# A change to a kernel

A Trainium2 kernel in Tile for eight cores. Each change is traced through the code before it is run; then its result is given, and at the end why.

## The inputs

From the reference program:

~~~python
D_MODEL = 1024
BATCH = 1
SEQ = 512
DEPTH = 1
D_CONV = 1024
CONV_K = 31
D_RNN = 1280
LRU_HEADS = 16
LRU_BLOCK = D_RNN // LRU_HEADS
LRU_CONV_K = 4
LRU_C = 8.0
D_FF = ((int(math.ceil(8 * D_MODEL / 3)) + 255) // 256) * 256
IN_SPLITS = (2 * D_CONV, D_RNN, D_RNN, D_MODEL, D_MODEL)
D_IN = sum(IN_SPLITS)
EPS = 1e-6
kernel_name = "hybrid_conformer_conv_rglru_gated_block"
_drawn_inputs = setup_float32
def setup_float32(seed: int = 0) -> dict:
    key = jax.random.key(0)
    ks = jax.random.split(key, 32)
    f32 = jnp.float32
    L = DEPTH
    def nrm(k, shape, fan_in, scale=1.0):
        return jax.random.normal(k, shape, f32) * (scale * fan_in ** -0.5)
    def small(k, shape, s=0.02):
        return jax.random.normal(k, shape, f32) * s
    x = jax.random.normal(ks[0], (BATCH, SEQ, D_MODEL), f32)
    a0 = jax.random.uniform(ks[16], (L, D_RNN), f32, 0.9, 0.999)
    lru_lambda = jnp.log(a0) - jnp.log1p(-a0)
    return {
        "x": x,
        "norm1_g": 1.0 + small(ks[1], (L, D_MODEL)),
        "w_in": nrm(ks[2], (L, D_MODEL, D_IN), D_MODEL),
        "b_in": small(ks[3], (L, D_IN)),
        "conv_dw_w": nrm(ks[4], (L, CONV_K, D_CONV), CONV_K),
        "conv_dw_b": small(ks[5], (L, D_CONV)),
        "conv_ln_g": 1.0 + small(ks[6], (L, D_CONV)),
        "conv_ln_b": small(ks[7], (L, D_CONV)),
        "conv_w_out": nrm(ks[8], (L, D_CONV, D_MODEL), D_CONV),
        "conv_b_out": small(ks[9], (L, D_MODEL)),
        "lru_conv_w": nrm(ks[10], (L, LRU_CONV_K, D_RNN), LRU_CONV_K),
        "lru_conv_b": small(ks[11], (L, D_RNN)),
        "lru_wa": nrm(ks[12], (L, LRU_HEADS, LRU_BLOCK, LRU_BLOCK), LRU_BLOCK),
        "lru_ba": small(ks[13], (L, D_RNN)),
        "lru_wx": nrm(ks[14], (L, LRU_HEADS, LRU_BLOCK, LRU_BLOCK), LRU_BLOCK),
        "lru_bx": small(ks[15], (L, D_RNN)),
        "lru_lambda": lru_lambda,
        "lru_w_out": nrm(ks[17], (L, D_RNN, D_MODEL), D_RNN),
        "w_mix_out": nrm(ks[18], (L, D_MODEL, D_MODEL), D_MODEL),
        "norm2_g": 1.0 + small(ks[19], (L, D_MODEL)),
        "ffn_w1": nrm(ks[20], (L, D_MODEL, D_FF), D_MODEL),
        "ffn_w3": nrm(ks[21], (L, D_MODEL, D_FF), D_MODEL),
        "ffn_w2": nrm(ks[22], (L, D_FF, D_MODEL), D_FF),
        "norm_f_g": 1.0 + small(ks[23], (D_MODEL,)),
    }
def setup_float32(seed=0):
    import zlib
    import numpy as np
    out = dict(_drawn_inputs(seed))
    spreads = {}
    factors = {'norm1_g': 5.179,
     'b_in': 2.971,
     'conv_dw_b': 16.362,
     'conv_ln_g': 40.078,
     'conv_ln_b': 42.212,
     'conv_b_out': 30.379,
     'lru_conv_b': 11.073,
     'lru_ba': 41.321,
     'lru_bx': 35.742,
     'norm2_g': 16.303,
     'norm_f_g': 24.489}
    for name, (base, spread) in spreads.items():
        noise = np.random.default_rng([zlib.crc32(name.encode()), seed]).standard_normal(out[name].shape)
        drawn = base * np.exp(spread * noise) if base else spread * noise
        out[name] = __import__('jax').numpy.asarray(drawn.astype(out[name].dtype))
    for name, factor in factors.items():
        out[name] = (out[name] * factor).astype(out[name].dtype)
    return out
def setup_inputs():
    return {k: jnp.asarray(v).astype(jnp.bfloat16) for k, v in setup_float32(0).items()}
~~~

## The kernel

This version passes the check below. Lines that stand in the diff are not repeated here, as marked.

~~~python
from concourse import bass, mybir
from concourse.masks import make_identity
AF = mybir.ActivationFunctionType
ALU = mybir.AluOpType
BF = mybir.dt.bfloat16
F32 = mybir.dt.float32
EIGHT = ("core_a", "core_b", "hbm")
GROUPS = [list(range(8))]
EPS = 1e-6
def input_shard_spec():
    return {
        "conv_dw_w": (None, None, EIGHT),
        "conv_dw_b": (None, EIGHT),
        "lru_conv_w": (None, None, EIGHT),
        "lru_conv_b": (None, EIGHT),
        "lru_wa": (None, EIGHT, None, None),
        "lru_wx": (None, EIGHT, None, None),
        "lru_ba": (None, EIGHT),
        "lru_bx": (None, EIGHT),
        "lru_lambda": (None, EIGHT),
        "ffn_w1": (None, None, EIGHT),
        "ffn_w3": (None, None, EIGHT),
        "ffn_w2": (None, EIGHT, None),
    }
def bc(ap, dim, n):
    a = ap.unsqueeze(dim)
    shape = list(a.shape)
    shape[dim] = n
    return a.broadcast_to(shape)
def kernel(tc, ins, outs):
    nc = tc.nc
    out = outs[0]
    from contextlib import ExitStack
# ... lines 34 to 44 stand in the diff
            return PS.tile(list(shape), dt, name="ps", tag="ps")
# ... lines 46 to 58 stand in the diff
        nsem = [0]
        def a2a(dst, src):
            s = cc.sems[nsem[0]]
            nsem[0] += 1
            inc = cc.remote_dma_broadcast_einops(dst, src, remote_sem=s, rearrange="R p S f -> S p R f")
            cc.wait_inc(s, inc, acquire=[dst])
        def ag(dst, src):
            s = cc.sems[nsem[0]]
# ... lines 67 to 96 stand in the diff
        mwv = ins["w_mix_out"][0].rearrange("(k p) c -> p k c", p=128)
# ... lines 98 to 108 stand in the diff
        for t, (o, n) in zip(w2, FT):
            nc.sync.dma_start(out=t[:], in_=ins["ffn_w2"][0, o:o + n, :])
        gF = sb([128, 512], BF, "gF")
        for h in range(2):
            nc.sync.dma_start(
# ... lines 114 to 153 stand in the diff
            c = sb([w, n], F32, name)
            nc.vector.tensor_copy(out=c[:], in_=t[:])
            return c
        ss = [sb([128, 1], F32, f"ss{i}") for i in range(4)]
# ... lines 158 to 214 stand in the diff
            in0=bc(sdel[:], 1, 32),
# ... lines 216 to 319 stand in the diff
        nc.vector.scalar_tensor_tensor(out=var[:], in0=ps_sq[:, 0:64], scalar=1.0 / 1024, in1=mu[:], op0=ALU.mult,
# ... lines 321 to 364 stand in the diff
        rstd = sb([128, 64], F32, "rstd")
# ... lines 366 to 428 stand in the diff
~~~

## The check

Each version is built for the chip and then run in the instruction-level simulator with its race detector on. The run must end, and the outputs must be finite and agree with the reference within bounds. A version can fail by a data race, a semaphore race, a deadlock, NaN or inf, wrong values, a read of memory that it has not written, or a refusal by the build. The simulator fills memory that was never written with NaN and refuses most reads of bytes that still belong to an earlier tile. Tile gives a tile its slot at its first write; tiles of one tag take their slots in the order in which the code first writes them, while other ready work may be reordered; a deadlock over slots is found when the kernel is built. The race detector takes semaphore waits and drains, with what follows from them, as order. Queue order serves between TensorE's matmuls and transposes, except in the row-tile case below; on another engine it does not order a compute instruction's write after an earlier compute instruction's read, whatever the distance. It also counts as data races, when nothing orders them, two engines on one PSUM bank and 32-partition quadrant, reads included; two matmuls from different row tiles of one tiling mode into one bank and quadrant; and two Pool instructions in which different Q7 cores both read or both write the same 16 partitions, the cores being counted from each operand's start partition. A wait on an engine's compute instruction covers its earlier compute instructions. Most reads of SBUF or PSUM bytes last written under another tensor's name are refused, padding included.

## Change 1, to the kernel above

~~~diff
--- before.py
+++ after.py
@@ -34,11 +34,15 @@
     with ExitStack() as es:
         es.enter_context(nc.allow_low_precision("bf16 activations"))
         es.enter_context(nc.allow_non_contiguous_dma("weight slices"))
+        es.enter_context(tc.manual_schedule(engines={mybir.EngineType.PE, mybir.EngineType.Activation}))
         P = es.enter_context(tc.sbuf_pool(name="sb", bufs=1))
         PS = es.enter_context(tc.psum_pool(name="ps", bufs=8))
-        reuse = dict(snd_f0="T", snd_f1="A", s1_0="junk0", s1_1="junk1", xc="x0", s1_2="x1", gel="x2", snd_h="x3",
-                     hs="w_rx", tha="w_a", snd_g="w_g", jo="hT0", snd_o="hT1", s3_0="hT2", s3_1="hT3", s3_2="hT4",
-                     fT0="hT5", fT1="hT6", fT2="hT7")
+        reuse = dict(hs="junk0", gel0="junk1", gel1="thg", snd_h0="s8a", snd_h1="s8b",
+                     xc="x0", xg="hT0", xn="hT1", un="hT2", ma="hT3", mb="hT4", squ="hT5", sqx="hT6", x2r="hT7",
+                     s1_0="x0", s1_1="x1", s1_2="x2", s3_0="hT0", s3_1="hT1", s3_2="hT2", sl_0="hT3", sl_1="hT4",
+                     sl_2="s8a", fT0="a_sb", fT1="u2", fT2="s8b", snd_f0="T0", snd_f1="T1", snd_f2="A0",
+                     jo="hT5", snd_o="hT1", th00="x0", th01="x1", th10="x2", th11="x3", tha="y0",
+                     snd_g="y1")
         def sb(shape, dt, name):
             return P.tile(shape, dt, name=name, tag=reuse.get(name, name))
         def ps(shape=(128, 512), dt=F32):
@@ -46,13 +50,14 @@
         def mm(o, l, r, start, stop, **kw):
             nc.tensor.matmul(o, lhsT=l, rhs=r, start=start, stop=stop, skip_group_check=True, **kw)
         rcv_g = sb([128, 8, 2, 64], BF, "rcv_g")
-        rcv_h = sb([80, 8, 2, 64], BF, "rcv_h")
+        rcv_h = [sb([80, 8, 64], BF, f"rcv_h{h}") for h in range(2)]
         rcv_u = sb([128, 8, 64], BF, "rcv_u")
-        rcv_x = [sb([128, 8, 4, 64], BF, f"rcv_x{i}") for i in range(2)]
+        rcv_x = [sb([128, 8, 2, 64], BF, f"rcv_x{i}") for i in range(4)]
         rcv_r = sb([128, 8, 64], F32, "rcv_r")
-        rcv_f = [sb([128, 8, 256], BF, f"rcv_f{i}") for i in range(2)]
-        rcv_o = sb([128, 8, 512], BF, "rcv_o")
-        shared = [rcv_g, rcv_h, rcv_u, *rcv_x, rcv_r, *rcv_f, rcv_o]
+        NP = ((0, 256), (256, 128), (384, 128))
+        rcv_f = [sb([128, 8, n], BF, f"rcv_f{i}") for i, (o, n) in enumerate(NP)]
+        rcv_o = [sb([128, 8, 256], BF, f"rcv_o{i}") for i in range(2)]
+        shared = [rcv_g, *rcv_h, rcv_u, *rcv_x, rcv_r, *rcv_f, *rcv_o]
         cc = es.enter_context(
             tc.collective(replica_groups=GROUPS, shared_outs=[t[:] for t in shared], sems=len(shared))
         )
@@ -67,30 +72,62 @@
             nsem[0] += 1
             inc = cc.remote_dma_broadcast_einops(dst, src, remote_sem=s, repeat="R p f -> S p R f")
             cc.wait_inc(s, inc, acquire=[dst])
-        pid = nc.sync.partition_id()
+        r1 = sb([8, 128], BF, "r1")
+        nc.scalar.dma_start(out=r1[:], in_=ins["norm1_g"][0].rearrange("(k p) -> k p", p=128))
+        rA = sb([14, 80], BF, "rA")
+        rB = sb([6, 80], BF, "rB")
+        nc.scalar.dma_start(out=rA[4:12, :], in_=ins["lru_conv_w"][0].rearrange("k (h p) -> (k h) p", p=80))
+        nc.scalar.dma_start(out=rA[12:14, :], in_=ins["lru_conv_b"][0].rearrange("(h p) -> h p", p=80))
+        rC = sb([34, 128], BF, "rC")
+        rD = sb([26, 128], BF, "rD")
         x_sb = [sb([128, 1024], BF, f"x{i}") for i in range(4)]
         for i in range(4):
             nc.sync.dma_start(out=x_sb[i][:], in_=ins["x"][0, i * 128:(i + 1) * 128, :])
-        w_in = ins["w_in"][0].rearrange("(k p) c -> p k c", p=128)
-        def win(off, per, name):
-            t = sb([128, 8, per], BF, name)
-            nc.sync.dma_start(out=t[:], in_=w_in[:, :, bass.ds(pid * per + off, per)])
-            return t
-        w_rx = win(2048, 160, "w_rx")
-        w_a = win(0, 128, "w_a")
-        w_g = win(1024, 128, "w_g")
+        ident = sb([128, 128], BF, "ident")
+        make_identity(nc, ident[:])
+        U = sb([128, 4, 540], BF, "U")
+        nc.gpsimd.memset(U[:, :, 0:32], 0.0)
+        zp = [sb([80, 515], BF, f"zp{h}") for h in range(2)]
+        for h in range(2):
+            nc.gpsimd.memset(zp[h][:, 0:3], 0.0)
+        pg = nc.gpsimd.partition_id()
+        b_in = ins["b_in"]
+        for j, c in ((0, 2048), (2, 3328)):
+            nc.gpsimd.dma_start(out=rA[j:j + 2, :],
+                                in_=b_in[0, bass.ds(pg * 160 + c, 160)].rearrange("(h p) -> h p", p=80))
+        for o, n in ((4, "lru_lambda"), (0, "lru_ba"), (2, "lru_bx")):
+            nc.gpsimd.dma_start(out=rB[o:o + 2, :], in_=ins[n][0].rearrange("(h p) -> h p", p=80))
         wab = [sb([80, 2, 80], BF, n) for n in ("lwa", "lwx")]
         for t, n in zip(wab, ("lru_wa", "lru_wx")):
             nc.gpsimd.dma_start(out=t[:], in_=ins[n][0].rearrange("h i j -> i h j"))
-        w_rg = win(3328, 160, "w_rg")
-        w_ga = win(4608, 128, "w_ga")
-        w_gb = win(5632, 128, "w_gb")
+        nc.gpsimd.dma_start(out=rC[0:31, :], in_=ins["conv_dw_w"][0])
+        nc.gpsimd.dma_start(out=rC[31:32, :], in_=ins["conv_dw_b"][:, :])
+        for j, c in ((32, 0), (33, 1024)):
+            nc.gpsimd.dma_start(out=rC[j:j + 1, :], in_=b_in[:, bass.ds(pg * 128 + c, 128)])
+        nc.gpsimd.dma_start(out=rD[0:2, :], in_=b_in[0, bass.ds(pg * 256 + 4608, 256)].rearrange("(b p) -> b p", p=128))
+        for o, n in ((2, "conv_ln_g"), (10, "conv_ln_b"), (18, "norm2_g")):
+            nc.gpsimd.dma_start(out=rD[o:o + 8, :], in_=ins[n][0].rearrange("(k p) -> k p", p=128))
+        pid = nc.sync.partition_id()
+        w_in = ins["w_in"][0].rearrange("(k p) c -> p k c", p=128)
+        def win(off, per, name, pieces):
+            t = sb([128, 8, per], BF, name)
+            n = 8 // pieces
+            for i in range(pieces):
+                nc.sync.dma_start(out=t[:, i * n:(i + 1) * n, :],
+                                  in_=w_in[:, i * n:(i + 1) * n, bass.ds(pid * per + off, per)])
+            return t
+        w_rx = win(2048, 160, "w_rx", 2)
+        w_a = win(0, 128, "w_a", 2)
+        w_g = win(1024, 128, "w_g", 2)
+        w_rg = win(3328, 160, "w_rg", 2)
+        w_gab = win(4608, 256, "w_gab", 2)
         x_own = sb([64, 1024], BF, "x_own")
         nc.sync.dma_start(out=x_own[:], in_=ins["x"][0, bass.ds(pid * 64, 64), :])
         lw = sb([80, 16, 1024], BF, "lw")
-        lwv = ins["lru_w_out"][0].rearrange("(h p) c -> p h c", p=80)
-        for i in range(4):
-            nc.sync.dma_start(out=lw[:, i * 4:(i + 1) * 4, :], in_=lwv[:, i * 4:(i + 1) * 4, :])
+        lwv = ins["lru_w_out"][0].rearrange("(r h p) c -> p h r c", p=80, h=2)
+        for h in range(2):
+            for i in range(2):
+                nc.sync.dma_start(out=lw[:, h * 8 + i * 4:h * 8 + i * 4 + 4, :], in_=lwv[:, h, i * 4:(i + 1) * 4, :])
         cw = sb([128, 8, 1024], BF, "cw")
         cwv = ins["conv_w_out"][0].rearrange("(k p) c -> p k c", p=128)
         mw = sb([128, 8, 1024], BF, "mw")
@@ -98,11 +135,13 @@
         for t, v in ((cw, cwv), (mw, mwv)):
             for i in range(4):
                 nc.sync.dma_start(out=t[:, i * 2:(i + 1) * 2, :], in_=v[:, i * 2:(i + 1) * 2, :])
+        bout = sb([1, 1024], BF, "bout")
+        nc.sync.dma_start(out=bout[:], in_=ins["conv_b_out"][:, :])
         w1 = sb([128, 8, 352], BF, "w1")
         w3 = sb([128, 8, 352], BF, "w3")
-        for t, n in ((w1, "ffn_w1"), (w3, "ffn_w3")):
-            v = ins[n][0].rearrange("(k p) c -> p k c", p=128)
-            for i in range(2):
+        for i in range(2):
+            for t, n in ((w1, "ffn_w1"), (w3, "ffn_w3")):
+                v = ins[n][0].rearrange("(k p) c -> p k c", p=128)
                 nc.sync.dma_start(out=t[:, i * 4:(i + 1) * 4, :], in_=v[:, i * 4:(i + 1) * 4, :])
         FT = ((0, 128), (128, 128), (256, 96))
         w2 = [sb([n, 1024], BF, f"w2_{i}") for i, (o, n) in enumerate(FT)]
@@ -114,40 +153,14 @@
                 out=gF[h * 64:(h + 1) * 64, :],
                 in_=bc(ins["norm_f_g"][h * 512:(h + 1) * 512], 0, 64),
             )
-        bout = sb([1, 1024], BF, "bout")
-        nc.sync.dma_start(out=bout[:], in_=ins["conv_b_out"][:, :])
-        pg = nc.gpsimd.partition_id()
-        r1 = sb([8, 128], BF, "r1")
-        nc.gpsimd.dma_start(out=r1[:], in_=ins["norm1_g"][0].rearrange("(k p) -> k p", p=128))
-        r80 = sb([20, 80], BF, "r80")
-        b_in = ins["b_in"][0]
-        nc.gpsimd.dma_start(out=r80[0:2, :], in_=b_in[bass.ds(pg * 160 + 2048, 160)].rearrange("(h p) -> h p", p=80))
-        nc.gpsimd.dma_start(out=r80[2:10, :], in_=ins["lru_conv_w"][0].rearrange("k (h p) -> (k h) p", p=80))
-        for o, n in ((10, "lru_conv_b"), (12, "lru_ba"), (14, "lru_bx"), (16, "lru_lambda")):
-            nc.gpsimd.dma_start(out=r80[o:o + 2, :], in_=ins[n][0].rearrange("(h p) -> h p", p=80))
-        nc.gpsimd.dma_start(out=r80[18:20, :], in_=b_in[bass.ds(pg * 160 + 3328, 160)].rearrange("(h p) -> h p", p=80))
-        r2 = sb([60, 128], BF, "r2")
-        nc.gpsimd.dma_start(out=r2[0:31, :], in_=ins["conv_dw_w"][0])
-        nc.gpsimd.dma_start(out=r2[31:32, :], in_=ins["conv_dw_b"][:, :])
-        for o, c in ((32, 0), (33, 1024), (34, 4608), (35, 5632)):
-            nc.gpsimd.dma_start(out=r2[o:o + 1, :], in_=b_in[bass.ds(pg * 128 + c, 128)].unsqueeze(0))
-        for o, n in ((36, "conv_ln_g"), (44, "conv_ln_b"), (52, "norm2_g")):
-            nc.gpsimd.dma_start(out=r2[o:o + 8, :], in_=ins[n][0].rearrange("(k p) -> k p", p=128))
-        ident = sb([128, 128], BF, "ident")
-        make_identity(nc, ident[:])
+        epst = sb([128, 1], F32, "epst")
+        nc.vector.memset(epst[:], EPS)
+        warm = sb([128, 1], F32, "warm")
+        nc.scalar.activation(out=warm[:], in_=epst[:], func=AF.Sqrt)
         ones = sb([128, 128], BF, "ones")
         nc.vector.memset(ones[:], 1.0)
-        epst = sb([128, 1], F32, "epst")
-        nc.vector.memset(epst[:], EPS)
         pairs = sb([128, 128], F32, "pairs")
-        for a in range(2):
-            nc.vector.tensor_copy(out=pairs[:, a * 64:(a + 1) * 64], in_=ident[:, 0:64])
-            nc.vector.tensor_tensor(out=pairs[:, a * 64:(a + 1) * 64], in0=pairs[:, a * 64:(a + 1) * 64],
-                                    in1=ident[:, 64:128], op=ALU.add)
         sdel = sb([128, 32], BF, "sdel")
-        nc.vector.tensor_tensor(out=sdel[:], in0=ident[:, 0:32], in1=ident[:, 32:64], op=ALU.add)
-        for j in (2, 3):
-            nc.vector.tensor_tensor(out=sdel[:], in0=sdel[:], in1=ident[:, j * 32:(j + 1) * 32], op=ALU.add)
         def turn(rows, n, w, name):
             t = ps((w, n), BF)
             nc.tensor.transpose(t[:], rows[:], ident[:n, :n])
@@ -158,57 +171,102 @@
         rs = [sb([128, 1], F32, f"rs{i}") for i in range(4)]
         dg = [sb([128, 128], BF, f"dg{i}") for i in range(4)]
         junk = [sb([128, 1024], BF, f"junk{i}") for i in range(2)]
+        nc.scalar.activation(out=junk[0][:], in_=x_sb[0][:], func=AF.Square, accum_out=ss[0][:])
+        nc.vector.scalar_tensor_tensor(out=junk[1][:], in0=x_sb[1][:], scalar=1.0, in1=x_sb[1][:],
+                                       op0=ALU.mult, op1=ALU.mult, accum_out=ss[1][:])
+        nc.scalar.activation(out=junk[0][:], in_=x_sb[2][:], func=AF.Square, accum_out=ss[2][:])
+        nc.vector.scalar_tensor_tensor(out=junk[1][:], in0=x_sb[3][:], scalar=1.0, in1=x_sb[3][:],
+                                       op0=ALU.mult, op1=ALU.mult, accum_out=ss[3][:])
+        g1 = turn(r1, 8, 128, "g1")
         for i in range(4):
-            if i % 2 == 0:
-                nc.scalar.activation(out=junk[0][:], in_=x_sb[i][:], func=AF.Square, accum_out=ss[i][:])
-            else:
-                nc.vector.scalar_tensor_tensor(out=junk[1][:], in0=x_sb[i][:], scalar=1.0, in1=x_sb[i][:],
-                                               op0=ALU.mult, op1=ALU.mult, accum_out=ss[i][:])
             nc.scalar.activation(out=ss[i][:], in_=ss[i][:], func=AF.Sqrt, scale=1.0 / 1024, bias=epst[:])
             nc.vector.reciprocal(out=rs[i][:], in_=ss[i][:])
             nc.vector.tensor_scalar(out=dg[i][:], in0=ident[:], scalar1=rs[i][:], scalar2=None, op0=ALU.mult)
-        g1 = turn(r1, 8, 128, "g1")
         hT = [sb([128, 512], BF, f"hT{k}") for k in range(8)]
+        cA = turn(rA, 14, 80, "cA")
+        for kk in range(2):
+            tk = [ps() for _ in range(4)]
+            for i in range(4):
+                for k in range(4):
+                    mm(tk[k][:, i * 128:(i + 1) * 128], x_sb[i][:, (kk * 4 + k) * 128:(kk * 4 + k + 1) * 128],
+                       dg[i][:], i == 0, True)
+            for k in range(4):
+                kx = kk * 4 + k
+                if k % 2 == 0:
+                    nc.scalar.activation(out=hT[kx][:], in_=tk[k][:], func=AF.Copy, scale=g1[:, kx:kx + 1])
+                else:
+                    nc.vector.tensor_scalar(out=hT[kx][:], in0=tk[k][:], scalar1=g1[:, kx:kx + 1], scalar2=None,
+                                            op0=ALU.mult)
+        d4 = sb([80, 8, 80], BF, "d4")
+        nc.gpsimd.tensor_tensor(out=d4[:], in0=bc(ident[:80, :80], 1, 8), in1=bc(cA[:, 4:12], 2, 80), op=ALU.mult)
+        def proj(w, c0, m):
+            t = ps()
+            for k in range(8):
+                mm(t[:m, :], w[:, k, c0:c0 + m], hT[k][:], k == 0, k == 7)
+            return t
+        trx = [ps(), ps()]
         for k in range(8):
-            t = ps()
-            for i in range(4):
-                mm(t[:, i * 128:(i + 1) * 128], x_sb[i][:, k * 128:(k + 1) * 128], dg[i][:], True, True)
-            if k % 2 == 0:
-                nc.scalar.activation(out=hT[k][:], in_=t[:], func=AF.Copy, scale=g1[:, k:k + 1])
-            else:
-                nc.vector.tensor_scalar(out=hT[k][:], in0=t[:], scalar1=g1[:, k:k + 1], scalar2=None, op0=ALU.mult)
-        c80 = turn(r80, 20, 80, "c80")
+            for h in range(2):
+                mm(trx[h][:80, :], w_rx[:, k, h * 80:h * 80 + 80], hT[k][:], k == 0, k == 7)
+        cB = turn(rB, 6, 80, "cB")
         hb = sb([80, 4], F32, "hb")
-        nc.vector.tensor_scalar(out=hb[:], in0=c80[:, 12:16], scalar1=0.5, scalar2=None, op0=ALU.mult)
-        sp = sb([80, 2], F32, "sp")
+        nc.vector.tensor_scalar(out=hb[:], in0=cB[:, 0:4], scalar1=0.5, scalar2=None, op0=ALU.mult)
+        sp4 = sb([80, 2], F32, "sp4")
         t1 = sb([80, 2], F32, "t1")
         t2 = sb([80, 2], F32, "t2")
-        lam = c80[:, 16:18]
+        lam = cB[:, 4:6]
         nc.vector.tensor_scalar(out=t1[:], in0=lam, scalar1=-1.0, scalar2=None, op0=ALU.mult)
         nc.vector.tensor_tensor(out=t1[:], in0=t1[:], in1=lam, op=ALU.min)
+        nc.vector.tensor_scalar(out=t2[:], in0=lam, scalar1=-1.0, scalar2=0.0, op0=ALU.mult, op1=ALU.max)
+        nc.scalar.activation(out=zp[0][:, 3:515], in_=trx[0][:80, :], func=AF.Identity, bias=cA[:, 0:1])
+        nc.vector.tensor_scalar(out=zp[1][:, 3:515], in0=trx[1][:80, :], scalar1=cA[:, 1:2], scalar2=None, op0=ALU.add)
         nc.scalar.activation(out=t1[:], in_=t1[:], func=AF.Exp)
         nc.scalar.activation(out=t1[:], in_=t1[:], func=AF.Ln, bias=1.0)
-        nc.vector.tensor_scalar(out=t2[:], in0=lam, scalar1=-1.0, scalar2=0.0, op0=ALU.mult, op1=ALU.max)
-        nc.vector.tensor_tensor(out=sp[:], in0=t1[:], in1=t2[:], op=ALU.add)
-        spm = sb([80, 3, 2], F32, "spm")
-        for j, f in enumerate((4.0, -4.0, -8.0)):
-            nc.vector.tensor_scalar(out=spm[:, j, :], in0=sp[:], scalar1=f, scalar2=None, op0=ALU.mult)
-        d4 = sb([80, 8, 80], BF, "d4")
-        nc.vector.tensor_tensor(out=d4[:], in0=bc(ident[:80, :80], 1, 8), in1=bc(c80[:, 2:10], 2, 80), op=ALU.mult)
-        c2 = turn(r2, 60, 128, "c2")
-        hbg = sb([128, 3], F32, "hbg")
-        nc.vector.tensor_scalar(out=hbg[:], in0=c2[:, 33:36], scalar1=0.5, scalar2=None, op0=ALU.mult)
+        nc.vector.tensor_tensor(out=sp4[:], in0=t1[:], in1=t2[:], op=ALU.add)
+        nc.vector.tensor_scalar(out=sp4[:], in0=sp4[:], scalar1=4.0, scalar2=None, op0=ALU.mult)
+        xb = [sb([80, 512], BF, f"xb{h}") for h in range(2)]
+        for h in range(2):
+            t = ps()
+            for k in range(4):
+                mm(t[:80, :], d4[:, 2 * k + h, :], zp[h][:, k:k + 512], k == 0, k == 3)
+            nc.vector.tensor_scalar(out=xb[h][:], in0=t[:80, :], scalar1=cA[:, 12 + h:13 + h], scalar2=None,
+                                    op0=ALU.add)
+        ta = proj(w_a, 0, 128)
+        th = [[sb([80, 512], F32, f"th{h}{gi}") for gi in range(2)] for h in range(2)]
+        y = [sb([80, 512], F32, f"y{h}") for h in range(2)]
+        T = [sb([80, 512], F32, f"T{h}") for h in range(2)]
+        A = [sb([80, 512], F32, f"A{h}") for h in range(2)]
+        A2 = [sb([80, 512], F32, f"A2{h}") for h in range(2)]
+        for h in range(2):
+            for gi in range(2):
+                t = ps()
+                mm(t[:80, :], wab[gi][:, h, :], xb[h][:], True, True)
+                nc.scalar.activation(out=th[h][gi][:], in_=t[:80, :], func=AF.Tanh, scale=0.5,
+                                     bias=hb[:, 2 * gi + h:2 * gi + h + 1])
+            nc.vector.tensor_scalar(out=y[h][:], in0=th[h][0][:], scalar1=1.0, scalar2=sp4[:, h:h + 1], op0=ALU.add,
+                                    op1=ALU.mult)
+            nc.scalar.activation(out=T[h][:], in_=y[h][:], func=AF.Tanh)
+            nc.scalar.activation(out=A2[h][:], in_=y[h][:], func=AF.Exp, scale=-2.0)
+            nc.scalar.activation(out=A[h][:], in_=y[h][:], func=AF.Exp, scale=-1.0)
+        cC = turn(rC, 34, 128, "cC")
+        a_sb = sb([128, 512], BF, "a_sb")
+        nc.vector.tensor_scalar(out=a_sb[:], in0=ta[:], scalar1=cC[:, 32:33], scalar2=None, op0=ALU.add)
+        hbg = sb([128, 1], F32, "hbg")
+        nc.vector.tensor_scalar(out=hbg[:], in0=cC[:, 33:34], scalar1=0.5, scalar2=None, op0=ALU.mult)
+        tg = proj(w_g, 0, 128)
+        thg = sb([128, 512], BF, "thg")
+        nc.scalar.activation(out=thg[:], in_=tg[:], func=AF.Tanh, scale=0.5, bias=hbg[:])
         W4 = sb([128, 4, 8], F32, "W4")
-        nc.vector.memset(W4[:], 0.0)
+        nc.gpsimd.memset(W4[:], 0.0)
         for g in range(4):
             for j in range(4):
-                src = c2[32 * g:32 * (g + 1), :]
-                if j < 3:
-                    nc.vector.tensor_scalar(out=W4[32 * j:32 * (j + 1), g, :], in0=src[:, 2 - j:31 - j + 0:4][:, :8],
-                                            scalar1=0.5, scalar2=None, op0=ALU.mult)
-                else:
-                    nc.vector.tensor_scalar(out=W4[96:128, g, 1:8], in0=src[:, 3:28:4],
-                                            scalar1=0.5, scalar2=None, op0=ALU.mult)
+                n = 8 if j < 3 else 7
+                src = cC[32 * g:32 * (g + 1), (2 - j) % 4:31:4]
+                nc.gpsimd.tensor_scalar(out=W4[32 * j:32 * (j + 1), g, 8 - n:8], in0=src[:, 0:n],
+                                        scalar1=0.5, scalar2=None, op0=ALU.mult)
+        nc.vector.tensor_tensor(out=sdel[:], in0=ident[:, 0:32], in1=ident[:, 32:64], op=ALU.add)
+        for j in (2, 3):
+            nc.vector.tensor_tensor(out=sdel[:], in0=sdel[:], in1=ident[:, j * 32:(j + 1) * 32], op=ALU.add)
         cL = sb([128, 4, 8, 32], BF, "cL")
         nc.vector.tensor_tensor(
             out=cL[:].rearrange("p g i c -> p (g i) c"),
@@ -216,104 +274,73 @@
             in1=bc(W4[:].rearrange("p g i -> p (g i)"), 2, 32),
             op=ALU.mult,
         )
-        def proj(w, c0, m):
-            t = ps()
-            for k in range(8):
-                mm(t[:m, :], w[:, k, c0:c0 + m], hT[k][:], k == 0, k == 7)
-            return t
-        zp = [sb([80, 515], BF, f"zp{h}") for h in range(2)]
-        for h in range(2):
-            nc.gpsimd.memset(zp[h][:, 0:3], 0.0)
-            t = proj(w_rx, h * 80, 80)
-            nc.scalar.activation(out=zp[h][:, 3:515], in_=t[:80, :], func=AF.Identity, bias=c80[:, h:h + 1])
-        U = sb([128, 4, 540], BF, "U")
-        nc.gpsimd.memset(U[:, :, 0:28], 0.0)
-        nc.gpsimd.memset(U[:, :, 28:32], 0.0)
-        ta = proj(w_a, 0, 128)
-        a_sb = sb([128, 512], BF, "a_sb")
-        nc.scalar.activation(out=a_sb[:], in_=ta[:], func=AF.Identity, bias=c2[:, 32:33])
-        tg = proj(w_g, 0, 128)
-        thg = sb([128, 512], BF, "thg")
-        nc.scalar.activation(out=thg[:], in_=tg[:], func=AF.Tanh, scale=0.5, bias=hbg[:, 0:1])
         u2 = sb([128, 512], BF, "u2")
         nc.vector.scalar_tensor_tensor(out=u2[:], in0=thg[:], scalar=1.0, in1=a_sb[:], op0=ALU.add, op1=ALU.mult)
-        xb = sb([80, 2, 512], BF, "xb")
-        for h in range(2):
-            t = ps()
-            for k in range(4):
-                mm(t[:80, :], d4[:, 2 * k + h, :], zp[h][:, k:k + 512], k == 0, k == 3)
-            nc.vector.tensor_scalar(out=xb[:, h, :], in0=t[:80, :], scalar1=c80[:, 10 + h:11 + h], scalar2=None,
-                                    op0=ALU.add)
         for g in range(4):
             for j in range(4):
-                e = (g * 4 + j) % 4
                 o = U[32 * j:32 * (j + 1), g, 28 + j:540]
                 i_ = u2[32 * g:32 * (g + 1), 0:512 - j]
-                if e == 1:
-                    nc.scalar.copy(out=o, in_=i_)
-                else:
-                    nc.vector.tensor_copy(out=o, in_=i_)
-        th = [sb([80, 2, 512], F32, f"th{i}") for i in range(2)]
-        for h in range(2):
-            for gi in range(2):
-                t = ps()
-                mm(t[:80, :], wab[gi][:, h, :], xb[:, h, :], True, True)
-                nc.scalar.activation(out=th[gi][:, h, :], in_=t[:80, :], func=AF.Tanh, scale=0.5,
-                                     bias=hb[:, 2 * gi + h:2 * gi + h + 1])
-        T = sb([80, 2, 512], F32, "T")
-        A = sb([80, 2, 512], F32, "A")
-        A2 = sb([80, 2, 512], F32, "A2")
-        for h in range(2):
-            for dst, j, f in ((T, 0, AF.Tanh), (A, 1, AF.Exp), (A2, 2, AF.Exp)):
-                nc.scalar.activation(out=dst[:, h, :], in_=th[0][:, h, :], func=f, scale=spm[:, j, h:h + 1],
-                                     bias=spm[:, j, h:h + 1])
+                (nc.gpsimd if j == 3 else nc.vector).tensor_copy(out=o, in_=i_)
         V = T
-        nc.vector.scalar_tensor_tensor(out=V[:], in0=A2[:], scalar=1.0, in1=T[:], op0=ALU.add, op1=ALU.mult)
-        nc.scalar.activation(out=V[:], in_=V[:], func=AF.Sqrt, scale=0.25)
-        IX = th[1]
-        nc.vector.scalar_tensor_tensor(out=IX[:], in0=th[1][:], scalar=1.0, in1=xb[:], op0=ALU.add, op1=ALU.mult)
-        nc.vector.tensor_tensor(out=IX[:], in0=IX[:], in1=V[:], op=ALU.mult)
+        IX = [th[h][1] for h in range(2)]
+        for h in range(2):
+            nc.vector.scalar_tensor_tensor(out=V[h][:], in0=A2[h][:], scalar=1.0, in1=T[h][:], op0=ALU.add,
+                                           op1=ALU.mult)
+            nc.vector.scalar_tensor_tensor(out=IX[h][:], in0=th[h][1][:], scalar=1.0, in1=xb[h][:], op0=ALU.add,
+                                           op1=ALU.mult)
+        for h in range(2):
+            nc.scalar.activation(out=V[h][:], in_=V[h][:], func=AF.Sqrt, scale=0.25)
         hs = sb([80, 2, 512], BF, "hs")
         for h in range(2):
-            nc.vector.tensor_tensor_scan(out=hs[:, h, :], data0=A[:, h, :], data1=IX[:, h, :], initial=0.0,
+            nc.vector.tensor_tensor(out=IX[h][:], in0=IX[h][:], in1=V[h][:], op=ALU.mult)
+            nc.vector.tensor_tensor_scan(out=hs[:, h, :], data0=A[h][:], data1=IX[h][:], initial=0.0,
                                          op0=ALU.mult, op1=ALU.add)
+        trg = [proj(w_rg, 0, 80)]
         tcv = ps()
         for i in range(8):
             for g in range(4):
                 mm(tcv[32 * g:32 * (g + 1), :], cL[:, g, i, :], U[:, g, 4 * i:4 * i + 512], i == 0, i == 7,
                    tile_position=(0, 32 * g))
         snd_u = sb([128, 512], BF, "snd_u")
-        nc.vector.tensor_scalar(out=snd_u[:], in0=tcv[:], scalar1=c2[:, 31:32], scalar2=None, op0=ALU.add)
-        gel = sb([80, 2, 512], BF, "gel")
-        for h in range(2):
-            t = proj(w_rg, h * 80, 80)
-            nc.scalar.activation(out=gel[:, h, :], in_=t[:80, :], func=AF.Gelu_apprx_tanh, bias=c80[:, 18 + h:19 + h])
-        snd_h = sb([80, 8, 2, 64], BF, "snd_h")
-        nc.vector.tensor_tensor(out=snd_h[:].rearrange("p s h t -> p h s t"),
-                                in0=hs[:].rearrange("p h (s t) -> p h s t", s=8),
-                                in1=gel[:].rearrange("p h (s t) -> p h s t", s=8), op=ALU.mult)
+        nc.vector.tensor_scalar(out=snd_u[:], in0=tcv[:], scalar1=cC[:, 31:32], scalar2=None, op0=ALU.add)
+        a2a(rcv_u[:], snd_u[:].rearrange("p (s t) -> p s t", s=8))
+        trg.append(proj(w_rg, 80, 80))
+        for h in range(2):
+            gel = sb([80, 512], BF, f"gel{h}")
+            nc.scalar.activation(out=gel[:], in_=trg[h][:80, :], func=AF.Gelu_apprx_tanh, bias=cA[:, 2 + h:3 + h])
+            snd_h = sb([80, 512], BF, f"snd_h{h}")
+            nc.vector.tensor_tensor(out=snd_h[:], in0=hs[:, h, :], in1=gel[:], op=ALU.mult)
+            a2a(rcv_h[h][:], snd_h[:].rearrange("p (s t) -> p s t", s=8))
+        cD = turn(rD, 26, 128, "cD")
+        hbd = sb([128, 2], F32, "hbd")
+        nc.vector.tensor_scalar(out=hbd[:], in0=cD[:, 0:2], scalar1=0.5, scalar2=None, op0=ALU.mult)
         snd_g = sb([128, 8, 2, 64], BF, "snd_g")
         tha = sb([128, 2, 512], BF, "tha")
-        for gi, w in enumerate((w_ga, w_gb)):
-            t = proj(w, 0, 128)
-            nc.scalar.activation(out=tha[:, gi, :], in_=t[:], func=AF.Tanh, scale=0.5, bias=hbg[:, 1 + gi:2 + gi])
+        for gi in range(2):
+            t = proj(w_gab, gi * 128, 128)
+            nc.scalar.activation(out=tha[:, gi, :], in_=t[:], func=AF.Tanh, scale=0.5, bias=hbd[:, gi:gi + 1])
             nc.vector.tensor_scalar(out=snd_g[:, :, gi, :], in0=tha[:, gi, :].rearrange("p (s t) -> p s t", s=8),
                                     scalar1=0.5, scalar2=0.5, op0=ALU.mult, op1=ALU.add)
-        a2a(rcv_u[:], snd_u[:].rearrange("p (s t) -> p s t", s=8))
         f2 = lambda t: t[:].rearrange("p s h t -> p s (h t)")
-        a2a(f2(rcv_h), f2(snd_h))
         a2a(f2(rcv_g), f2(snd_g))
+        gate = rcv_g[:].rearrange("p r b t -> p (r b) t")
+        squ = sb([128, 8, 64], BF, "squ")
+        nc.scalar.activation(out=squ[:], in_=rcv_u[:], func=AF.Square)
         ps_mu = ps()
         for r in range(8):
             mm(ps_mu[:, 0:64], ones[:], rcv_u[:, r, :], r == 0, r == 7)
-        squ = sb([128, 8, 64], BF, "squ")
-        nc.scalar.activation(out=squ[:], in_=rcv_u[:], func=AF.Square)
+        ps_b = ps()
+        def lru_out(h):
+            for r in range(8):
+                for c in range(8):
+                    mm(ps_b[:, c * 64:(c + 1) * 64], lw[:, h * 8 + r, c * 128:(c + 1) * 128], rcv_h[h][:, r, :],
+                       h == 0 and r == 0 and c == 0, h == 1 and r == 7)
         ps_sq = ps()
         for r in range(8):
             mm(ps_sq[:, 0:64], ones[:], squ[:, r, :], r == 0, r == 7)
         mu = sb([128, 64], F32, "mu")
         nc.vector.tensor_scalar(out=mu[:], in0=ps_mu[:, 0:64], scalar1=1.0 / 1024, scalar2=None, op0=ALU.mult)
-        xc = sb([128, 8, 64], F32, "xc")
+        xc = sb([128, 8, 64], BF, "xc")
         nc.vector.tensor_tensor(out=xc[:], in0=rcv_u[:], in1=bc(mu[:], 1, 8), op=ALU.subtract)
         var = sb([128, 64], F32, "var")
         nc.vector.tensor_tensor(out=mu[:], in0=mu[:], in1=mu[:], op=ALU.mult)
@@ -321,44 +348,51 @@
                                        op1=ALU.subtract)
         nc.vector.tensor_scalar(out=var[:], in0=var[:], scalar1=0.0, scalar2=None, op0=ALU.max)
         nc.scalar.activation(out=var[:], in_=var[:], func=AF.Sqrt, bias=epst[:])
-        nc.vector.reciprocal(out=var[:], in_=var[:])
-        nc.vector.tensor_tensor(out=xc[:], in0=xc[:], in1=bc(var[:], 1, 8), op=ALU.mult)
+        nc.scalar.activation(out=warm[:], in_=epst[:], func=AF.Silu)
+        xg = sb([128, 8, 64], BF, "xg")
+        nc.vector.tensor_tensor(out=xg[:], in0=xc[:], in1=bc(cD[:, 2:10], 2, 64), op=ALU.mult)
+        rv = sb([128, 64], F32, "rv")
+        nc.vector.reciprocal(out=rv[:], in_=var[:])
+        xn = sb([128, 8, 64], BF, "xn")
         un = sb([128, 8, 64], BF, "un")
-        for k in range(8):
-            nc.scalar.activation(out=un[:, k, :], in_=xc[:, k, :], func=AF.Silu, scale=c2[:, 36 + k:37 + k],
-                                 bias=c2[:, 44 + k:45 + k])
-        ps_b = ps()
-        for hh in range(16):
-            for c in range(8):
-                mm(ps_b[:, c * 64:(c + 1) * 64], lw[:, hh, c * 128:(c + 1) * 128], rcv_h[:, hh // 2, hh % 2, :],
-                   hh == 0 and c == 0, hh == 15)
+        for q in range(2):
+            k4 = slice(4 * q, 4 * q + 4)
+            nc.vector.tensor_tensor(out=xn[:, k4, :], in0=xg[:, k4, :], in1=bc(rv[:], 1, 4), op=ALU.mult)
+            nc.vector.tensor_tensor(out=xn[:, k4, :], in0=xn[:, k4, :], in1=bc(cD[:, 10 + 4 * q:14 + 4 * q], 2, 64),
+                                    op=ALU.add)
+            nc.scalar.activation(out=un[:, k4, :], in_=xn[:, k4, :], func=AF.Silu)
+        v3 = lambda t: t[:].rearrange("p (c t) -> p c t", c=8)
+        lru_out(0)
+        lru_out(1)
+        mb = sb([128, 8, 64], BF, "mb")
+        nc.vector.tensor_tensor(out=mb[:], in0=v3(ps_b), in1=gate[:, 8:16, :], op=ALU.mult)
         ps_a = ps()
         for c in range(8):
             mm(ps_a[:, c * 64:(c + 1) * 64], bout[:, c * 128:(c + 1) * 128], ones[0:1, 0:64], c == 0, False)
-        for k in range(8):
-            for c in range(8):
-                mm(ps_a[:, c * 64:(c + 1) * 64], cw[:, k, c * 128:(c + 1) * 128], un[:, k, :], False, k == 7)
-        v3 = lambda t: t[:].rearrange("p (c t) -> p c t", c=8)
-        mb = sb([128, 8, 64], BF, "mb")
+        for q in range(2):
+            for k in range(4 * q, 4 * q + 4):
+                for c in range(8):
+                    mm(ps_a[:, c * 64:(c + 1) * 64], cw[:, k, c * 128:(c + 1) * 128], un[:, k, :], False, k == 7)
         ma = sb([128, 8, 64], BF, "ma")
-        nc.vector.tensor_tensor(out=mb[:], in0=v3(ps_b), in1=rcv_g[:, :, 1, :], op=ALU.mult)
-        nc.vector.tensor_tensor(out=ma[:], in0=v3(ps_a), in1=rcv_g[:, :, 0, :], op=ALU.mult)
-        nc.vector.tensor_tensor(out=ma[:], in0=ma[:], in1=mb[:], op=ALU.add)
+        for q in range(2):
+            k4 = slice(4 * q, 4 * q + 4)
+            nc.vector.tensor_tensor(out=ma[:, k4, :], in0=v3(ps_a)[:, k4, :], in1=gate[:, k4, :], op=ALU.mult)
+            nc.vector.tensor_tensor(out=ma[:, k4, :], in0=ma[:, k4, :], in1=mb[:, k4, :], op=ALU.add)
         ps_x = ps()
         for c in range(8):
             mm(ps_x[:, c * 64:(c + 1) * 64], x_own[:, c * 128:(c + 1) * 128], ident[:64, :64], c == 0, False)
-        for k in range(8):
-            for c in range(8):
-                mm(ps_x[:, c * 64:(c + 1) * 64], mw[:, k, c * 128:(c + 1) * 128], ma[:, k, :], False, k == 7)
-        snd_x = [sb([128, 4, 64], BF, f"snd_x{i}") for i in range(2)]
-        for i in range(2):
-            nc.vector.tensor_tensor(out=snd_x[i][:], in0=v3(ps_x)[:, 4 * i:4 * i + 4, :],
-                                    in1=bc(c2[:, 52 + 4 * i:56 + 4 * i], 2, 64), op=ALU.mult)
+        snd_x = [sb([128, 2, 64], BF, f"snd_x{i}") for i in range(4)]
+        sqx = sb([128, 8, 64], BF, "sqx")
+        for i in range(4):
+            c2 = slice(2 * i, 2 * i + 2)
+            for c in (2 * i, 2 * i + 1):
+                for k in range(8):
+                    mm(ps_x[:, c * 64:(c + 1) * 64], mw[:, k, c * 128:(c + 1) * 128], ma[:, k, :], False, k == 7)
+            nc.vector.tensor_tensor(out=snd_x[i][:], in0=v3(ps_x)[:, c2, :], in1=bc(cD[:, 18 + 2 * i:20 + 2 * i], 2, 64),
+                                    op=ALU.mult)
             ag(rcv_x[i][:].rearrange("p r c t -> p r (c t)"), snd_x[i][:].rearrange("p c t -> p (c t)"))
-        sqx = sb([128, 8, 64], BF, "sqx")
-        nc.scalar.activation(out=sqx[:], in_=v3(ps_x), func=AF.Square)
+            nc.scalar.activation(out=sqx[:, c2, :], in_=v3(ps_x)[:, c2, :], func=AF.Square)
         x2r = sb([128, 8, 64], BF, "x2r")
-        nc.scalar.copy(out=x2r[:], in_=v3(ps_x))
         ps_v = ps()
         for r in range(8):
             mm(ps_v[:, 0:64], ones[:], sqx[:, r, :], r == 0, r == 7)
@@ -366,63 +400,78 @@
         nc.scalar.activation(out=rstd[:], in_=ps_v[:, 0:64], func=AF.Sqrt, scale=1.0 / 1024, bias=epst[:])
         nc.vector.reciprocal(out=rstd[:], in_=rstd[:])
         ag(rcv_r[:], rstd[:])
-        rB = rcv_r[:].rearrange("p r t -> p (r t)")
+        nc.scalar.copy(out=x2r[:], in_=v3(ps_x))
+        nc.scalar.activation(out=warm[:], in_=epst[:], func=AF.Silu)
+        for a in range(2):
+            nc.gpsimd.tensor_tensor(out=pairs[:, a * 64:(a + 1) * 64], in0=ident[:, 0:64],
+                                    in1=ident[:, 64:128], op=ALU.add)
+        rB_ = rcv_r[:].rearrange("p r t -> p (r t)")
+        up = [[ps(), ps()] for _ in FT]
+        def ffn_up(fi, cs):
+            o, n = FT[fi]
+            for w, t in zip((w1, w3), up[fi]):
+                for c in cs:
+                    mm(t[:n, :].rearrange("p (r t) -> p r t", r=8), w[:, c, o:o + n], rcv_x[c // 2][:, :, c % 2, :],
+                       c == 0, c == 7)
+        for i in range(3):
+            for fi in range(3):
+                ffn_up(fi, (2 * i, 2 * i + 1))
         fT = []
         for fi, (o, n) in enumerate(FT):
-            pair = []
-            for w in (w1, w3):
-                t = ps()
-                for c in range(8):
-                    mm(t[:n, :].rearrange("p (r t) -> p r t", r=8), w[:, c, o:o + n], rcv_x[c // 4][:, :, c % 4, :],
-                       c == 0, c == 7)
-                pair.append(t)
+            ffn_up(fi, (6, 7))
             s1 = sb([n, 512], F32, f"s1_{fi}")
             s3 = sb([n, 512], BF, f"s3_{fi}")
             f = sb([n, 512], BF, f"fT{fi}")
-            nc.vector.tensor_tensor(out=s1[:], in0=pair[0][:n, :], in1=rB[:n, :], op=ALU.mult)
+            nc.vector.tensor_tensor(out=s1[:], in0=up[fi][0][:n, :], in1=rB_[:n, :], op=ALU.mult)
             sl = sb([n, 512], BF, f"sl_{fi}")
             nc.scalar.activation(out=sl[:], in_=s1[:], func=AF.Silu)
-            nc.vector.tensor_tensor(out=s3[:], in0=pair[1][:n, :], in1=rB[:n, :], op=ALU.mult)
+            nc.vector.tensor_tensor(out=s3[:], in0=up[fi][1][:n, :], in1=rB_[:n, :], op=ALU.mult)
             nc.vector.tensor_tensor(out=f[:], in0=sl[:], in1=s3[:], op=ALU.mult)
             fT.append(f)
+        nc.scalar.activation(out=warm[:], in_=epst[:], func=AF.Sqrt)
         ps_o = ps()
         for h in range(2):
             for q in range(4):
                 mm(ps_o[64 * h:64 * (h + 1), q * 128:(q + 1) * 128], x2r[:, 4 * h + q, :], ident[:], q == 0, False,
                    tile_position=(0, 64 * h))
-        for nn in range(2):
-            sf = sb([128, 8, 256], BF, f"snd_f{nn}")
-            for s2 in range(4):
-                t = ps()
-                for b in range(2):
-                    s = 2 * s2 + b
-                    for fi in range(3):
-                        for h in range(2):
-                            mm(t[64 * h:64 * (h + 1), b * 256:(b + 1) * 256], fT[fi][:, s * 64:(s + 1) * 64],
-                               w2[fi][:, h * 512 + nn * 256:h * 512 + nn * 256 + 256], fi == 0, fi == 2,
-                               tile_position=(0, 64 * h))
-                o = sf[:, 2 * s2:2 * s2 + 2, :]
-                i_ = t[:].rearrange("p (b c) -> p b c", b=2)
-                if s2 % 2 == 0:
+        for nn, (co, cn) in enumerate(NP):
+            sf = sb([128, 8, cn], BF, f"snd_f{nn}")
+            per = 512 // cn
+            tn = [ps() for _ in range(8 // per)]
+            for fi in range(3):
+                for s in range(8):
+                    for h in range(2):
+                        mm(tn[s // per][64 * h:64 * (h + 1), (s % per) * cn:(s % per + 1) * cn],
+                           fT[fi][:, s * 64:(s + 1) * 64], w2[fi][:, h * 512 + co:h * 512 + co + cn],
+                           fi == 0 and s % per == 0, fi == 2, tile_position=(0, 64 * h))
+            for j, t in enumerate(tn):
+                o = sf[:, per * j:per * j + per, :]
+                i_ = t[:].rearrange("p (b c) -> p b c", b=per)
+                if j % 2 == 0:
                     nc.scalar.copy(out=o, in_=i_)
                 else:
                     nc.vector.tensor_copy(out=o, in_=i_)
             a2a(rcv_f[nn][:], sf[:])
-        for nn in range(2):
+        ps_p = ps()
+        jo = sb([128, 512], BF, "jo")
+        so = [sb([128, 1], F32, f"so{i}") for i in range(len(NP))]
+        for nn, (co, cn) in enumerate(NP):
             for r in range(8):
-                mm(ps_o[:, nn * 256:(nn + 1) * 256], ident[:], rcv_f[nn][:, r, :], False, r == 7)
-        so = sb([128, 1], F32, "so")
-        jo = sb([128, 512], BF, "jo")
-        nc.scalar.activation(out=jo[:], in_=ps_o[:], func=AF.Square, accum_out=so[:])
-        ps_p = ps()
-        mm(ps_p[:, 0:1], pairs[:], so[:], True, True)
+                mm(ps_o[:, co:co + cn], ident[:], rcv_f[nn][:, r, :], False, r == 7)
+            nc.scalar.activation(out=jo[:, co:co + cn], in_=ps_o[:, co:co + cn], func=AF.Square, accum_out=so[nn][:])
+        for nn in range(len(NP)):
+            mm(ps_p[:, 0:1], pairs[:], so[nn][:], nn == 0, nn == len(NP) - 1)
         ro = sb([128, 1], F32, "ro")
         nc.scalar.activation(out=ro[:], in_=ps_p[:, 0:1], func=AF.Sqrt, scale=1.0 / 1024, bias=epst[:])
         nc.vector.reciprocal(out=ro[:], in_=ro[:])
         snd_o = sb([128, 512], BF, "snd_o")
-        nc.vector.scalar_tensor_tensor(out=snd_o[:], in0=ps_o[:], scalar=ro[:], in1=gF[:], op0=ALU.mult, op1=ALU.mult)
-        ag(rcv_o[:], snd_o[:])
         ov = out[0].rearrange("(r t) c -> t r c", t=64)
-        for h in range(2):
-            eng = nc.sync if h == 0 else nc.scalar
-            eng.dma_start(out=ov[:, :, h * 512:(h + 1) * 512], in_=rcv_o[64 * h:64 * (h + 1), :, :])
+        for q in range(2):
+            cs = slice(q * 256, q * 256 + 256)
+            nc.vector.scalar_tensor_tensor(out=snd_o[:, cs], in0=ps_o[:, cs], scalar=ro[:], in1=gF[:, cs],
+                                           op0=ALU.mult, op1=ALU.mult)
+            ag(rcv_o[q][:], snd_o[:, cs])
+            for h in range(2):
+                eng = nc.sync if h == 0 else nc.scalar
+                eng.dma_start(out=ov[:, :, h * 512 + q * 256:h * 512 + q * 256 + 256],
+                              in_=rcv_o[q][64 * h:64 * (h + 1), :, :])
~~~

### Trace

1. Hunks in order. The context gains `tc.manual_schedule` for PE and Activation, and `reuse` is rewritten. `rcv_h`, `rcv_x`, `rcv_f`, `rcv_o` are split. Row loads become `rA`, `rB`, `rC`, `rD`, with `w_ga`/`w_gb` merged into `w_gab` and `lw` reordered by h. Squares, hT, gate, softplus and scan code is split per head. `d4`, `W4`, `pairs` and the j == 3 copies of `U` move to Pool. Sends are finer, the layer norm uses bf16, FFN up tiles interleave, and the last product runs in three column pieces.

2. Do semaphores match sends? `shared` holds 1+2+1+4+1+3+2 = 14 tensors. Calls: u, h0, h1, g, four x, r, three f, two o, also 14. `nsem` reaches 14 and stops at `cc.sems[13]`, so each send has its own semaphore.

3. Is space at risk? Receive buffers total 31744 bytes per partition, weights about 101 KB, x/hT/junk 20 KB, T/A/A2/y with `snd_f0` 18 KB, the rest about 25 KB. That is near 197 KB of the about 208 KiB that the Trainium skill's SBUF page leaves. It fits, with more than 5 KiB spare.

4. Does a one-slot tag deadlock? x0 carries x0, `th00`, `xc`, `s1_0`: the last x0 read is the hT product, `th00` ends in `y`, and `xc` ends in `xg`, each before the next write. hT1 carries hT1, `xn`, `s3_1`, `snd_o`; hT1 ends with the second `proj(w_gab, ...)`, before `xn`. hT7 goes to `x2r`, hT5 to `squ` then `jo`. s8a holds `snd_h0` then `sl_2`; s8b holds `snd_h1` then `fT2`. thg is read by `u2` before `gel1`. y0 ends at the Exp calls before `tha`. T0 grows to 4096 bytes for `snd_f0`, long after the scan. No tag is needed backwards.

5. PSUM slots, eight. `ta` lives until `a_sb`, which needs `cC`; from `ta` that is `ta`, four gate tiles, `cC`: six. In the FFN, six `up` tiles plus `ps_x` and `ps_v` make eight, and both of the latter free through `rstd` and `x2r`, which precede Silu work on Activation. Then `ps_o`, four `tn`, two, two; copies free them. `ps_b` takes its slot only at `lru_out(0)`. No cycle appears between the two fixed orders: V's Sqrt needs only earlier products, and `gel0` needs `trg[0]`, produced earlier on PE.

6. Start flags. `mm(tk[k]..., i == 0, True)`: i=0 clears the bank, and i=1..3 find clear bits on fresh columns and overwrite. `ps_b` starts once at h=0, r=0, c=0. In `tn`, `fi == 0 and s % per == 0` starts once per bank for each 64-partition half: for nn=1, per=4, s=0 and s=4 start the two tiles, s=1..3 overwrite, and fi=1,2 add. The halves lie in different quadrants. `ps_o` starts at q == 0 per half, and the later `ident` products add. `ps_x` is read between its writes on DVE and Activation, but Tile orders same-bank accesses of two engines.

7. Row indices. cA: 0:2 rx bias, 2:4 rg bias, 4:12 taps, 12:14 conv bias, matching uses `0:1`, `2 + h`, `4:12`, `12 + h`. cB: ba, bx, lambda; `hb[:, 2*gi+h]` agrees. cC: 31 conv bias, 32, 33 as used. cD: 0:2 gates, 2:10 gain, 10:18 shift, 18:26 norm2; the last slice is 24:26. `w_gab` at pid*256+4608 gives block 2r+b, so gate 0:8 is the first gate and 8:16 the second. `lw[:, h*8+r]` matches "(r h p)".

8. Arithmetic. y = 4·sp·(1+tanh); T = tanh(y), A = exp(−y), A2 = exp(−2y), the same as the old scale and bias pairs. W4 columns: j=0 takes 2..30, j=1 1..29, j=2 0..28 (eight each), j=3 3..27 (seven, into 1:8). The old slices are equal. The layer norm multiplies by gain, then rv, then adds shift; bf16 rounding is the only difference.

9. Pool operands: `cA`, `cC`, `ident`, `u2` are SBUF copies; `turn` ends in `sb`. No PSUM operand reaches Pool.

10. Pool cores. `W4[32*j:...]` and `U[96:128...]` start at shifted partitions, so cores 0 and 1 write 96..127, where `memset(U[:, :, 0:32])` used cores 6 and 7; column 31 overlaps. Is it ordered? PE's conv products wait on `d4`, a later Pool instruction if the early memsets keep their place, and `u2` follows from later PE work, so the wait carries back to the memset. `d4` against `W4` is ordered through PE's `cC` transpose in the same way.

11. `nc.gpsimd.memset(W4[:], 0.0)` against the `W4` slices: at j=1 core 0 writes 32..47, which core 2 cleared. If the memset, ready from the start, lands before `d4`, step 10 covers it. If after, the order rests on Tile's semaphore for this tracked overlapping write, and Tile is given charge of all semaphores.

12. `pairs` depends only on `ident`, read by core 2 at 32..47, whereas a slice of `cC` or `u2` at 32 is read by core 0. No shared bytes join these reads. Hoisted before `d4`, it is covered; placed between `d4` and the shifted work, or right after the last copy, no printed line orders it. Pool idles until `cA` or `cC` arrives, and ready work may move there. This stays possible, not established.

13. Outputs: `ov` columns h*512+q*256 for q=0,1 cover all 1024; `rcv_o[q]` halves match. `so` pieces are summed into `ps_p` with one start.

14. Weighing: slots, flags, indices and semaphores all close. The riskiest new access is the shifted Pool work beside `memset(W4[:])` and `pairs`; the closing line is `d4`'s product on PE, whose wait covers Pool work issued before it. A data race there is the main alternative. The forecast is a pass, with moderate confidence.

Verdict before the run: it passes the check (chance of passing: 58 in 100).

### Result

The version passed the check.

## Why change 1 passed

A near version deadlocked:

~~~text
concourse.bass_interp.DeadlockException: Deadlock detected!
Tile A20_389 (needed by I-399, InstActivation from kernel.py::249) is waiting for a slot of tag 'U' of pool 'sb' (bufs=1); all of that tag's slots are held by U_140.
If the tiles on a line above must be live at the same time, raise bufs= for their tag or give some of them another tag.
Core 0, ins I-400, InstActivation from kernel.py::250 deadlocked waiting for instruction I-399, InstActivation from kernel.py::249 to start in instruction I-400
Core 0, ins I-403, InstActivation from kernel.py::244 deadlocked waiting for instruction I-400, InstActivation from kernel.py::250 to start in instruction I-403
[cut]
~~~

From that version to this one:

~~~diff
--- before.py
+++ after.py
@@ -42,5 +42,5 @@
                      s1_0="x0", s1_1="x1", s1_2="x2", s3_0="hT0", s3_1="hT1", s3_2="hT2", sl_0="hT3", sl_1="hT4",
                      sl_2="s8a", fT0="a_sb", fT1="u2", fT2="s8b", snd_f0="T0", snd_f1="T1", snd_f2="A0",
-                     jo="hT5", snd_o="hT1", th00="x0", th01="x1", th10="x2", th11="x3", A20="U", tha="y0",
+                     jo="hT5", snd_o="hT1", th00="x0", th01="x1", th10="x2", th11="x3", tha="y0",
                      snd_g="y1")
         def sb(shape, dt, name):
~~~

The easiest break was the slot life of `U`. It takes its slot at `nc.gpsimd.memset(U[:, :, 0:32], 0.0)` and keeps it until the last `U[:, g, 4 * i:4 * i + 512]` product into `tcv`.

Those products need the copies of `u2`. `u2` needs `thg`, an Activation Tanh that the code writes after the `A2[h]` Exp. `tc.manual_schedule` names Activation, and the message shows that engine held in sequence: I-400 waits for I-399 to start, and I-403 for I-400.

The near version mapped `A20="U"`. Its message says that A20_389, needed by I-399, waits for a slot of tag 'U', all held by U_140. So the first `A2[0]` write waits for `U` to be released, the release waits for `thg`, and `thg` stands behind I-399 on the same engine. The printed message is cut; the link through `thg` comes from the code.

Here `reuse` has no `A20` entry, so `reuse.get(name, name)` gives that tile its own tag. The rule, from the message and the code: with `bufs=1`, the old tile's last reader must not depend on an instruction ordered behind the new tile's first write. Tile found the near fault while building, so no program reached a chip.

The trace in hindsight. One summary line is false: step 1 says that squares, hT and softplus are split per head, but the squares are per row tile of `x`, hT is formed in two groups of four tiles, and `sp4` is one [80, 2] tile for both heads. Nothing later rests on that line. The forecast was right, but step 4, which closes tags with "No tag is needed backwards", names neither `U` nor `A20`, the pair that the near run shows to be decisive. Step 5 touches the two fixed orders, but not for SBUF slots.

The recount agrees: 14 sends on 14 semaphores, 31744 receive bytes, six live `up` tiles plus `ps_x` and `ps_v`, column 31 shared by the memset and the j == 3 copy.

Step 12 left open where `pairs` is scheduled. The pass settles that the simulated schedule raised no Pool race; another placement is not run, and the pass settles nothing about the chip. Step 11 leaned on Tile's semaphores for the overlapping write if the memset lands after `d4`, and no race was reported there.

To carry over. When a tag map in a one-slot pool changes under a manually ordered engine, follow the old tile to its last reader and check that nothing on that path stands behind the new tile's first write on that engine. Include tiles written early by a memset and filled late, as `U` is.
